# Program-order scheduling of PE, Activation and DVE across the row-product, feed-forward and closing stages

A Trainium2 kernel in Tile, reviewed for correctness before it was run.

## The reference

~~~python
import math
import jax, jax.numpy as jnp
from jax import lax
import numpy as np
D_MODEL = 2048
BATCH = 1
SEQ = 256
DEPTH = 1
HEAD_DIM = 128
A_Q_HEADS = 8
A_KV_HEADS = 2
A_GROUP = A_Q_HEADS // A_KV_HEADS
A_HALF_WINDOW = 128
A_BLOCK = 128
B_PATTERNS = ((128, 1), (512, 4), (2048, 16))
B_N_GROUPS = len(B_PATTERNS)
B_HEADS_PER_GROUP = 4
B_HEADS = B_N_GROUPS * B_HEADS_PER_GROUP
B_BLOCK = 64
N_BUCKETS = 32
MAX_DISTANCE = 1024
N_BIAS_HEADS = A_Q_HEADS + B_HEADS
A_Q_W = A_Q_HEADS * HEAD_DIM
A_KV_W = A_KV_HEADS * HEAD_DIM
B_W = B_HEADS * HEAD_DIM
B_OUT_W = B_HEADS_PER_GROUP * HEAD_DIM
IN_PROJ_W = A_Q_W + 2 * A_KV_W + 3 * B_W + 2 * D_MODEL
D_FF = 11 * D_MODEL // 4
CONV_WIDTH = 3
PLE_DIM = 256
RMS_EPS = 1e-6
NEG_INF = -1e30
kernel_name = "hybrid_gated_window_dilated_encoder"
def rms_norm(x, g):
    xf = x.astype(jnp.float32)
    y = xf * lax.rsqrt(jnp.mean(xf * xf, axis=-1, keepdims=True) + RMS_EPS)
    return (y * g.astype(jnp.float32)).astype(x.dtype)
def t5_bucket(rel):
    half = N_BUCKETS // 2
    max_exact = half // 2
    n = jnp.abs(rel)
    side = jnp.where(rel > 0, half, 0)
    nf = jnp.maximum(n, 1).astype(jnp.float32)
    large = max_exact + (jnp.log(nf / max_exact) / math.log(MAX_DISTANCE / max_exact)
                         * (half - max_exact)).astype(jnp.int32)
    large = jnp.minimum(large, half - 1)
    return side + jnp.where(n < max_exact, n, large)
def band_bias(table, half_w, blk, dilation):
    rel = (jnp.arange(blk + 2 * half_w)[None, :] - half_w) - jnp.arange(blk)[:, None]
    b = table[t5_bucket(rel * dilation)]
    return jnp.transpose(b, (2, 0, 1))
def banded_attention(q, k, v, bias, half_w, blk, sink=None):
    n, hkv, g, L, hd = q.shape
    nb = -(-L // blk)
    lp = nb * blk
    kw = blk + 2 * half_w
    q = jnp.pad(q, ((0, 0), (0, 0), (0, 0), (0, lp - L), (0, 0)))
    pad_kv = ((0, 0), (0, 0), (half_w, lp - L + half_w), (0, 0))
    k = jnp.pad(k, pad_kv)
    v = jnp.pad(v, pad_kv)
    kidx = jnp.arange(nb)[:, None] * blk + jnp.arange(kw)[None, :]
    kb = jnp.take(k, kidx, axis=2)
    vb = jnp.take(v, kidx, axis=2)
    qb = q.reshape(n, hkv, g, nb, blk, hd)
    s = jnp.einsum('nhgbqd,nhbkd->nhgbqk', qb, kb).astype(jnp.float32) * (hd ** -0.5)
    s = s + bias[None, :, :, None].astype(jnp.float32)
    kpos = (kidx - half_w)[:, None, :]
    qpos = (jnp.arange(nb)[:, None] * blk + jnp.arange(blk)[None, :])[:, :, None]
    valid = (jnp.abs(kpos - qpos) <= half_w) & (kpos >= 0) & (kpos < L)
    s = jnp.where(valid, s, NEG_INF)
    m = jnp.max(s, axis=-1)
    if sink is not None:
        sk = sink.astype(jnp.float32)[None, :, :, None, None]
        m = jnp.maximum(m, sk)
    pexp = jnp.exp(s - m[..., None])
    denom = jnp.sum(pexp, axis=-1)
    if sink is not None:
        denom = denom + jnp.exp(sk - m)
    out = jnp.einsum('nhgbqk,nhbkd->nhgbqd', pexp.astype(v.dtype), vb).astype(jnp.float32)
    out = (out / denom[..., None]).astype(v.dtype)
    lse = m + jnp.log(denom)
    out = out.reshape(n, hkv, g, lp, hd)[:, :, :, :L]
    lse = lse.reshape(n, hkv, g, lp)[:, :, :, :L]
    return out, lse
def windowed_gqa(q, k, v, table, sink):
    b, s, _ = q.shape
    q = q.reshape(b, s, A_KV_HEADS, A_GROUP, HEAD_DIM).transpose(0, 2, 3, 1, 4)
    k = k.reshape(b, s, A_KV_HEADS, HEAD_DIM).transpose(0, 2, 1, 3)
    v = v.reshape(b, s, A_KV_HEADS, HEAD_DIM).transpose(0, 2, 1, 3)
    bias = band_bias(table[:, :A_Q_HEADS], A_HALF_WINDOW, A_BLOCK, 1).reshape(
        A_KV_HEADS, A_GROUP, A_BLOCK, A_BLOCK + 2 * A_HALF_WINDOW)
    out, _ = banded_attention(q, k, v, bias, A_HALF_WINDOW, A_BLOCK,
                              sink.reshape(A_KV_HEADS, A_GROUP))
    return out.transpose(0, 3, 1, 2, 4).reshape(b, s, A_Q_W)
def to_residue(t, dil):
    b, s, h, hd = t.shape
    return t.reshape(b, s // dil, dil, h, hd).transpose(0, 2, 3, 1, 4).reshape(b * dil, h, s // dil, hd)
def dilated_attention(q, k, v, table):
    b, s, _ = q.shape
    hg = B_HEADS_PER_GROUP
    qg = q.reshape(b, s, B_N_GROUPS, hg, HEAD_DIM)
    kg = k.reshape(b, s, B_N_GROUPS, hg, HEAD_DIM)
    vg = v.reshape(b, s, B_N_GROUPS, hg, HEAD_DIM)
    outs = []
    lses = []
    for gi, (window, dil) in enumerate(B_PATTERNS):
        half = window // (2 * dil)
        L = s // dil
        h0 = A_Q_HEADS + gi * hg
        bias = band_bias(table[:, h0:h0 + hg], half, B_BLOCK, dil)[:, None]
        o, lse = banded_attention(to_residue(qg[:, :, gi], dil)[:, :, None],
                                  to_residue(kg[:, :, gi], dil),
                                  to_residue(vg[:, :, gi], dil), bias, half, B_BLOCK)
        outs.append(o[:, :, 0].reshape(b, dil, hg, L, HEAD_DIM).transpose(0, 3, 1, 2, 4).reshape(b, s, hg, HEAD_DIM))
        lses.append(lse[:, :, 0].reshape(b, dil, hg, L).transpose(0, 3, 1, 2).reshape(b, s, hg))
    alpha = jax.nn.softmax(jnp.stack(lses, axis=0), axis=0)
    y = jnp.sum(alpha[..., None] * jnp.stack(outs, axis=0).astype(jnp.float32), axis=0)
    return y.astype(q.dtype).reshape(b, s, B_OUT_W)
def dwconv_centred(t, w, bias):
    pad = CONV_WIDTH // 2
    s = t.shape[1]
    tp = jnp.pad(t, ((0, 0), (pad, pad), (0, 0)))
    acc = tp[:, 0:s] * w[0]
    for j in range(1, CONV_WIDTH):
        acc = acc + tp[:, j:j + s] * w[j]
    return acc + bias
def setup_inputs(seed: int = 0) -> dict:
    key = jax.random.key(seed)
    ks = jax.random.split(key, 20)
    f32 = jnp.float32
    def nrm(k, shape, scale):
        return jax.random.normal(k, shape, f32) * scale
    def gain(k, shape):
        return 1.0 + 0.05 * jax.random.normal(k, shape, f32)
    return {
        "x": nrm(ks[0], (BATCH, SEQ, D_MODEL), 1.0),
        "p": nrm(ks[1], (DEPTH, BATCH, SEQ, PLE_DIM), 1.0),
        "rel_bias_table": nrm(ks[2], (N_BUCKETS, N_BIAS_HEADS), 0.5),
        "attn_norm": gain(ks[3], (DEPTH, D_MODEL)),
        "w_in": nrm(ks[4], (DEPTH, D_MODEL, IN_PROJ_W), D_MODEL ** -0.5),
        "sink_a": nrm(ks[5], (DEPTH, A_Q_HEADS), 0.5),
        "w_branch_a": nrm(ks[6], (DEPTH, A_Q_W, D_MODEL), A_Q_W ** -0.5),
        "w_branch_b": nrm(ks[7], (DEPTH, B_OUT_W, D_MODEL), B_OUT_W ** -0.5),
        "w_out": nrm(ks[8], (DEPTH, D_MODEL, D_MODEL), D_MODEL ** -0.5),
        "ffn_norm": gain(ks[9], (DEPTH, D_MODEL)),
        "w_ffn_gate": nrm(ks[10], (DEPTH, D_MODEL, D_FF), D_MODEL ** -0.5),
        "w_ffn_up": nrm(ks[11], (DEPTH, D_MODEL, D_FF), D_MODEL ** -0.5),
        "conv_w": nrm(ks[12], (DEPTH, CONV_WIDTH, D_FF), CONV_WIDTH ** -0.5),
        "conv_b": nrm(ks[13], (DEPTH, D_FF), 0.02),
        "w_ffn_down": nrm(ks[14], (DEPTH, D_FF, D_MODEL), D_FF ** -0.5),
        "ple_norm": gain(ks[15], (DEPTH, D_MODEL)),
        "w_ple_gate": nrm(ks[16], (DEPTH, D_MODEL, D_MODEL), D_MODEL ** -0.5),
        "w_ple_proj": nrm(ks[17], (DEPTH, PLE_DIM, D_MODEL), PLE_DIM ** -0.5),
        "final_norm": gain(ks[18], (D_MODEL,)),
    }
def reference(x, p, rel_bias_table, attn_norm, w_in, sink_a, w_branch_a, w_branch_b, w_out,
              ffn_norm, w_ffn_gate, w_ffn_up, conv_w, conv_b, w_ffn_down,
              ple_norm, w_ple_gate, w_ple_proj, final_norm):
    split_points = np.cumsum([A_Q_W, A_KV_W, A_KV_W, B_W, B_W, B_W, D_MODEL]).tolist()
    for i in range(DEPTH):
        h = rms_norm(x, attn_norm[i])
        proj = h @ w_in[i]
        qa, ka, va, qb, kb, vb, ga, gb = jnp.split(proj, split_points, axis=-1)
        ya = windowed_gqa(qa, ka, va, rel_bias_table, sink_a[i])
        yb = dilated_attention(qb, kb, vb, rel_bias_table)
        merged = jax.nn.sigmoid(ga) * (ya @ w_branch_a[i]) + jax.nn.sigmoid(gb) * (yb @ w_branch_b[i])
        x = x + merged @ w_out[i]
        hf = rms_norm(x, ffn_norm[i])
        g = dwconv_centred(hf @ w_ffn_gate[i], conv_w[i], conv_b[i])
        x = x + (jax.nn.gelu(g) * (hf @ w_ffn_up[i])) @ w_ffn_down[i]
        gate_p = jax.nn.sigmoid(rms_norm(x, ple_norm[i]) @ w_ple_gate[i])
        x = x + gate_p * (p[i] @ w_ple_proj[i])
    return rms_norm(x, final_norm)
_drawn_inputs = setup_inputs
def setup_inputs(seed=0):
    import zlib
    import numpy as np
    out = dict(_drawn_inputs(seed))
    spreads = {}
    factors = {'attn_norm': 6.223, 'sink_a': 8.0, 'conv_b': 25.226, 'ple_norm': 54.928, 'ffn_norm': 6.725}
    for name, (base, spread) in spreads.items():
        noise = np.random.default_rng([zlib.crc32(name.encode()), seed]).standard_normal(out[name].shape)
        drawn = base * np.exp(spread * noise) if base else spread * noise
        out[name] = __import__('jax').numpy.asarray(drawn.astype(out[name].dtype))
    for name, factor in factors.items():
        out[name] = (out[name] * factor).astype(out[name].dtype)
    return out
~~~

## The kernel before

This version deadlocked:

~~~text
DeadlockException: Deadlock detected!
Tile bank_10946 (needed by I-10947, InstMatmult from kernel.py::831) is waiting for a slot of tag 'b7' of pool 'ps' (bufs=1); all of that tag's slots are held by bank_10934.
If the tiles on a line above must be live at the same time, raise bufs= for their tag or give some of them another tag.
  line 1149, in kernel: with tile.TileContext(nc) as tc:
~~~

Parts that the change does not touch are left out, as marked.

~~~python
import math
from collections import deque
from contextlib import ExitStack
from functools import partial
import numpy as np
import concourse.bass as bass
import concourse.tile as tile
from concourse import mybir
from concourse._compat import with_exitstack
F32 = mybir.dt.float32
FR = mybir.dt.float32r
AF = mybir.ActivationFunctionType
ALU = mybir.AluOpType
AX = mybir.AxisListType
P = 128
T = 256
D = 2048
KC = D // P
HD = 128
QH, KVH = 8, 2
GRP = QH // KVH
HALF_A = 128
PATTERNS = ((128, 1), (512, 4), (2048, 16))
NG, HG = 3, 4
BH = NG * HG
NH = QH + BH
NBUCK = 32
MAXD = 1024
FF = 11 * D // 4
FC = FF // P
FHALF = FC // 2
EPS = 1e-6
NEG = -1e30
SCALE = HD ** -0.5
PIECE = 16
SUB = 8
AW = 3 * P
BW = T + 1
HALVES = [slice(t * P, (t + 1) * P) for t in range(2)]
TWINS = [slice(t, T, 2) for t in range(2)]
GELU_C = math.sqrt(2.0 / math.pi)
QA, KA, VA = 0, 8, 10
QB, KB, VB = 12, 24, 36
GA, GB = 48, 64
# ... lines 45 to 74 left out
FIRST = 7
START = FIRST + 1
WARM = 8
JOINT = 4
LAG = 2
JOINED = 2
WIDE = 2 * T
_JOBS = _plan()
NA = len(_JOBS)
ALT = "ZsZZsZZs"
GATES = ("sssssYYs", "YsYYsYYs", "YsYYsYYs", "YsYYsYYs")
OUTS = ("ZsZZsZZs", "ZZsZZsZs")
DOWN = ("YYsYsYsYsYs", "ZsZZsZsZsZs")
ORDER = {"D1": (0, 2, 1, 3, 5, 4, 6, 7)}
# ... lines 89 to 142 left out
_PIECES, _STAGES = _pieces()
_NPIECES = len(_PIECES)
# ... lines 145 to 158 left out
_UNITS, _UNITS_OF = _unit_list()
_FBLOCKS = [(u, o) for p, (kind, _) in enumerate(_PIECES) if kind == "f" for u in _UNITS_OF[p]
            for o in range(_UNITS[u][2] - _UNITS[u][1])]
_LAST_OF = {u: o for u, o in _FBLOCKS}
_EARLY = [0] + list(np.cumsum([_LAST_OF[u] + 1 for u in range(40)]))
STORE = {"w": 40, "v": 16}
RAW = 64
@with_exitstack
def _encoder(ctx: ExitStack, tc, xt, pt, xrow, cols, gainrow, table, onehot, mask, ident_in, wts, out):
    nc = tc.nc
    const = ctx.enter_context(tc.tile_pool(name="const", bufs=1))
    wpool = ctx.enter_context(tc.tile_pool(name="wpool", bufs=1))
    big = ctx.enter_context(tc.tile_pool(name="big", bufs=1))
    dram = ctx.enter_context(tc.tile_pool(name="dram", bufs=1, space=bass.MemoryType.DRAM))
    ps = ctx.enter_context(tc.tile_pool(name="ps", bufs=1, space=bass.MemoryType.PSUM))
    sc = ctx.enter_context(tc.tile_pool(name="sc", bufs=2))
    BANK = {"M2": 0, "M3": 1, "M4": 2, "M1": 3, "M7": 4, "M5": 5, "M6": 6, "P22": 7}
    RING = {"acc": (0, 1, 2), "sp": (3, 4), "pt": (5, 6), "misc": (7,), "e": (0, 1, 2, 3, 5, 6, 4)}
    turns = {"acc": 1}
    def bank(which, *shape):
# ... lines 179 to 184 left out
        return ps.tile(list(shape) or [P, 2 * T], F32, name="bank", tag="b%d" % which, bufs=1)
    def view(a, offset, *dims):
        return bass.AP(tensor=a.tensor, offset=a.offset + offset, ap=[a.ap[0], *([step, n] for step, n in dims)])
    flat = big.tile([P, KC + KC * T], F32, name="x", tag="R1")
    x = flat[:, KC:].rearrange("p (k t) -> p k t", t=T)
    cl = const.tile([P, 3 * KC + 4 * FC + QH], F32, name="cl")
    nc.scalar.dma_start(flat[:, :KC + T], xt[:, :KC + T])
    ident = const.tile([P, P], F32, name="ident")
    ones = const.tile([P, P], F32, name="ones")
    nc.vector.memset(ones, 1.0)
    mhalf = const.tile([P, 4], F32, name="mhalf")
    nc.vector.memset(mhalf, -0.5)
    warm = const.tile([P, 4], F32, name="warm")
# ... lines 198 to 210 left out
    rawt = wpool.tile([P, RAW * P], F32, name="raw")
# ... lines 212 to 214 left out
    def extend(which, pool):
        store[which] = [pool.tile([P, STORE[which] * P], FR, name=which + half) for half in ("h", "l")]
# ... lines 217 to 249 left out
    def sum_ahead(p):
        z = _PIECES[p][0] == "Z"
        ahead[p] = dram.tile([P, (1 + z) * WIDE], F32, name="ahead%d" % p)
# ... lines 253 to 467 left out
    def gather(acc, scale=1.0, u=None, keep=lambda ins: ins):
        t = sc.tile([P, T], F32, name="t")
        keep(nc.scalar.activation(t, acc[:, T:], AF.Copy, scale=scale))
        if u is None:
            u = sc.tile([P, T], F32, name="u")
# ... lines 473 to 489 left out
    def root(s, n):
        v = sc.tile([P, n], F32, name="rv")
        nc.vector.tensor_scalar(v, s, 1.0 / D, EPS, op0=ALU.mult, op1=ALU.add)
        r = sc.tile([P, n], F32, name="rr", bufs=4)
        nc.gpsimd.tensor_tensor(r, v, mhalf[:, :n], op=ALU.pow)
        return r
    def diagonal(r):
        dg = sc.tile([P, T], F32, name="rdg", bufs=1)
# ... lines 498 to 500 left out
    def spread(key, dg):
        b = bank("misc", P, T)
        nc.tensor.matmul(b, ones, dg, start=True, stop=True)
        rt[key] = sc.tile([P, T], F32, name="rms", bufs=1)
# ... lines 505 to 527 left out
    ap_ = att.enter_context(tc.tile_pool(name="att", bufs=2))
    ya = big.tile([P, QH, 2 * T], FR, name="ya")
    yb = {}
    hs = big.tile([P, KC, 2 * T], FR, name="hs", tag="R0")
    tot = ap_.tile([P, T], F32, name="tot", bufs=1)
    oh = ap_.tile([NBUCK, 2 * T], F32, name="oh", tag="near", bufs=1)
    mk = ap_.tile([NH, 2 * T], F32, name="mk", tag="s1", bufs=2)
    tb = ap_.tile([NBUCK, NH], F32, name="tb", tag="k", bufs=7)
# ... lines 536 to 555 left out
    squares = ap_.tile([P, 4, T], F32, name="squares", tag="s3", bufs=1)
    def square(c):
        q = ap_.tile([P, 4, T], F32, name="sq4", tag="v%d" % (2 + c % 2 * 2), bufs=1) if c else squares
# ... lines 559 to 577 left out
    def first_gather(i):
        firsts[i] = gather(firsts[i], SCALE if _JOBS[i][0] == "q" else 1.0,
                           ap_.tile([P, T], F32, name="first", tag="k", bufs=7), keep)
# ... lines 581 to 590 left out
    rows = ap_.tile([NH, 2 * T], F32, name="rows", tag="s1", bufs=2)
    keep(nc.vector.tensor_tensor(rows, b, mk, op=ALU.add))
    hold = dram.tile([NH, 2 * T], F32, name="hold")
    nc.sync.dma_start(hold, rows)
    hb = big.tile([P, QH * AW + BH * BW], F32, name="hb", tag="R1")
# ... lines 596 to 614 left out
    def scores(heads, y):
        n = len(heads)
        wide = T if n == 1 else 2 * T
        s = ap_.tile([P, 2, wide], F32, name="s", tag="s%d" % n, bufs=2 if n == 1 else 1)
# ... lines 619 to 633 left out
        mx = ap_.tile([P, 2], F32, name="mx")
        nc.vector.tensor_reduce(mx, s, axis=AX.X, op=ALU.max)
        nm = ap_.tile([P, 2], F32, name="nm")
# ... lines 637 to 641 left out
        den = ap_.tile([P, 2], F32, name="den")
        for t in range(2):
            nc.scalar.activation(s[:, t, :], s[:, t, :], AF.Exp, bias=nm[:, t:t + 1], accum_out=den[:, t:t + 1])
        if n == 1:
            es = ap_.tile([P, 2], F32, name="es")
            nc.scalar.activation(es, nm, AF.Exp, bias=sk)
            nc.vector.tensor_tensor(den, den, es, op=ALU.add)
        rd = ap_.tile([P, 32], F32, name="rd")
# ... lines 650 to 653 left out
    def turn(s):
        n = s.shape[-1] // P
        near = ap_.tile([P, 2, 2, T], FR, name="near", bufs=1)
        far = ap_.tile([P, 2, T], F32, name="far", bufs=1) if n > 2 else None
# ... lines 658 to 668 left out
    def values(w, heads, y):
# ... lines 670 to 677 left out
        if y >= QH:
            yb[y - QH] = big.tile([P, 2 * T], FR, name="yb", tag="yb%d" % (y - QH))
# ... lines 680 to 685 left out
        nc.scalar.activation(hi, ov, AF.Copy)
        nc.vector.tensor_tensor(lo, ov, hi.bitcast(F32), op=ALU.subtract)
    def attend(i, heads, y):
        def first():
            s = scores(heads, y)
            def second():
                w = turn(s)
                at((i + 3, 4), values, w, heads, y)
            at((i + 2, 11 if len(heads) == 1 else 12), second)
        at((i + 1, 9), first)
    def after(job, i, acc, u=None):
        kind, n = job[0], job[1]
        if kind == "v":
            near = n[0] < KVH + HG
            for e, h in enumerate(n):
                vs[h] = []
            w = len(n) * P
            if near:
                v = ap_.tile([P, 2, 2, w], FR, name="v", tag="v%d" % len(n), bufs=1)
            else:
                j = (n[0] - KVH) % HG
                v = [big.tile([P, 2, T], F32, name="vf", tag="yb%d" % (j + i)) for i in range(2)]
            for t in range(2):
                c = t if near else 2 + t
                a, r = acc[t][:, :w], rc[0][:, c:c + 1]
                if near:
                    nc.scalar.activation(v[:, t, 0], a, AF.Copy, scale=r)
                    nc.vector.scalar_tensor_tensor(v[:, t, 1], a, r, v[:, t, 0].bitcast(F32),
                                                   op0=ALU.mult, op1=ALU.subtract)
                else:
                    for i in range(2):
                        nc.scalar.activation(v[i][:, t], a[:, i * T:(i + 1) * T], AF.Copy, scale=r)
                for e, h in enumerate(n):
                    c = slice(e * P, (e + 1) * P)
                    vs[h].append((v[:, t, 0, c], v[:, t, 1, c]) if near else
                                 v[e // 2][:, t, e % 2 * P:(e % 2 + 1) * P])
            return
        u = u or gather(acc, SCALE if kind == "q" else 1.0)
        near = n < (QH if kind == "q" else KVH) + HG
        if near:
            r = ap_.tile([P, 2 * T], FR, name=kind + "f", bufs=4 if kind == "q" else 2)
            nc.vector.tensor_tensor(u, u, rt[0], op=ALU.mult)
            if kind == "k":
                halves(r, u)
            elif n < QH:
                halves(r, u[:, ::-1])
            else:
                for c in (0, T):
                    o = paired(r[:, c:c + T], True)
                    if c == 0:
                        nc.scalar.activation(o, pairs(u), AF.Copy)
                    else:
                        nc.vector.tensor_tensor(o, pairs(u), paired(r.bitcast(F32), True), op=ALU.subtract)
        else:
            r = ap_.tile([P, T], F32, name=kind, bufs=4 if kind == "q" else 7)
            nc.vector.tensor_tensor(paired(r, kind == "q"), pairs(u), pairs(rt[0]), op=ALU.mult)
        if kind == "k":
            ks[n] = r
            return
        qs[n] = r
        if n < QH:
            attend(max(i, n + START), [(n, n // GRP)], n)
        elif (n - QH) // HG == NG - 1:
            j = (n - QH) % HG
            attend(i, [(QH + g * HG + j, KVH + g * HG + j) for g in range(NG)], QH + j)
    def summed(*stages):
        return [p for stage in stages for p in _STAGES[stage] if _PIECES[p][0] in "ZY"]
    slots = [(i, k) for i in range(FIRST + 1, NA)
             for k in (range(0, KC, KC // len(_JOBS[i][1])) if _JOBS[i][0] == "v" else (0,))]
    spread_sums(summed("B0", "B1", "B2", "B3", "D0"), slots)
    spread_sums(summed("D1"), [("B%d" % j, i, 0) for j in range(4) for i in range(8)])
    for i, job in enumerate(_JOBS):
        kind, n = job[:2]
        if i < FIRST:
            if i >= 2:
                first_gather(i)
            continue
        if i == FIRST:
            rms([(FIRST, 4), (FIRST, 10)], tot, 0, HALVES + TWINS)
            for c, (h0, h) in enumerate([(0, 4), (4, 4), (8, 4), (12, 4), (16, 4)]):
                at(((FIRST, 8), (START + 1, 8), (START + 3, 8), (START + 5, 8), (START + 7, 8))[c], bias, h0, h)
        if kind == "v":
            acc = value_product(i, n[0] >= KVH + HG, len(n))
        else:
            acc = product(i, lambda k: hs[:, k, :], KC, "acc")
        if i == FIRST:
            for e in range(FIRST):
                late = max(e - KVH, 0)
                at((START + late, 5 if late else 13), after, _JOBS[e], START, None, firsts[e])
            at((START, 13), after, job, START, acc)
        else:
            after(job, i, acc)
    held["out"] = "M1"
    cut = [slice(n * WIDE, (n + 1) * WIDE) for n in range(4)]
    def open_tok():
        att.close()
        held["tok"] = ctx.enter_context(tc.tile_pool(name="tok", bufs=1))
        extend("v", held["tok"])
    def outputs():
        held["c"] = [held["tok"].tile([P, 2 * WIDE], F32, name="c", tag="c%d" % (t + 1)) for t in range(2)]
        return held["c"]
    def row_sums(stage, last, finish):
        names = ("M2", "M3", "M4", "P22")
        def first():
            c = outputs()
            a = held["accs"]
            nc.scalar.activation(c[0][:, cut[0]], a["M1"], AF.Copy)
            nc.vector.tensor_tensor(c[0][:, cut[1]], c[0][:, cut[0]], a["M6"], op=ALU.subtract)
            nc.vector.tensor_tensor(c[1][:, cut[0]], a["M7"], c[0][:, cut[1]], op=ALU.add)
            nc.vector.tensor_tensor(c[0][:, cut[1]], a["M5"], c[0][:, cut[1]], op=ALU.subtract)
            nc.vector.tensor_tensor(c[1][:, cut[1]], a["M5"], c[1][:, cut[0]], op=ALU.subtract)
        def end(t, n):
            finish(t, n, held["accs"][names[2 * t + n]])
        at((stage, last, 0), first)
        for t in range(2):
            for n in range(2):
                at((stage, last, 2 * (2 * t + n + 1)), end, t, n)
    def quads(stage, moving, combos, finish):
        last = len(_STAGES[stage]) - 1
        row_sums(stage, last, finish)
        quad_stage(stage, moving, combos)
        run_due(stage, last, 8)
    def sums_of(u, tag, s=None):
        tok = held["tok"]
        f = tok.tile([P, 4, P], F32, name="cmb")
        x11, x21, x12, x22 = (u[:, k, t * P:(t + 1) * P] for k in range(2) for t in range(2))
        nc.vector.tensor_tensor(f[:, 0], x21, x22, op=ALU.subtract)
        nc.vector.tensor_tensor(f[:, 2], x11, x21, op=ALU.subtract)
        nc.vector.tensor_tensor(f[:, 1], x11, f[:, 0], op=ALU.subtract)
        nc.vector.tensor_tensor(f[:, 3], x12, f[:, 1], op=ALU.subtract)
        if s is None:
            s = tok.tile([P, 2, 4, P], FR, name="S", tag="S%d" % tag if tag < 5 else "act2")
        nc.scalar.activation(s[:, 0], f, AF.Copy)
        nc.vector.tensor_tensor(s[:, 1], f, s[:, 0].bitcast(F32), op=ALU.subtract)
        return s
    combos, ends = {}, {}
    def combine(key, m, pair, tag):
        u = held["tok"].tile([P, 2, T], F32, name="pair", bufs=2)
        both = m[:, 2 * pair:2 * pair + 2].bitcast(F32)
        nc.vector.tensor_tensor(u, both[:, :, :T], both[:, :, T:], op=ALU.add)
        combos[key, pair] = sums_of(u, tag)
    def turn_back(which, pair, dst, src, scale):
        p = bank(which, P, 2, T)
        for k in range(2):
            for t in range(2):
                nc.tensor.transpose(p[:, k, t * P:(t + 1) * P], src(t)[:, k * P:(k + 1) * P], ident)
        if scale is None:
            d = dst[:, 2 * pair:2 * pair + 2]
            nc.scalar.activation(d[:, :, :T], p, AF.Copy, scale=0.5)
            nc.vector.scalar_tensor_tensor(d[:, :, T:], p, 0.5, d[:, :, :T].bitcast(F32),
                                           op0=ALU.mult, op1=ALU.subtract)
        else:
            for k in range(2):
                gained(dst[:, 2 * pair + k, :], p[:, k], gain(scale, 2 * pair + k))
    def merged_pair(which, pair, c):
        turn_back(which, pair, held["merged"], lambda t: c[t][:, pair % 2 * T:(pair % 2 + 1) * T], None)
    def merged_turns(stage, j, c):
        for i, when in enumerate(((stage, 0, 3), (stage, 1, 1))):
            at(when, merged_pair, "P22", 2 * j + i, c)
    def halved(r):
        h = sc.tile([P, 2], F32, name="rh", bufs=1)
        nc.vector.tensor_scalar(h, r[:, :2], 0.5, None, op0=ALU.mult)
        return h
    at(("B0", 3, 0), open_tok)
    for i, when, tag in ((5, (3, 6), 2), (6, (4, 5), 3), (0, (5, 5), 0), (2, (6, 5), 1), (3, (7, 2), 5)):
        at(("B0", *when), combine, "hs", hs, i, tag)
    rh = halved(rc[0])
    def load_rows(n):
        if n == 0:
            held["rows"] = big.tile([P, 2, D], F32, name="xr", tag="ya")
        keep(nc.sync.dma_start(held["rows"][:, :, cut[n]], xrow[:, :, cut[n]]))
    for n in range(2):
        at(("bb3", 0, 4 * n), load_rows, n)
    in_order = lambda *engines: tc.manual_schedule(engines={getattr(mybir.EngineType, e) for e in engines})
    ordered = ctx.enter_context(ExitStack())
    for j in range(4):
        def gated(t, n, a):
            c = held["c"][t][:, cut[n]]
            nc.vector.tensor_tensor(c, a, c, op=ALU.add)
            a = c
            nc.scalar.activation(c, a, AF.Tanh, scale=rh[:, t:t + 1])
        if j == 1:
            ordered.enter_context(in_order("PE"))
            at(("ba1", 0, 0), combine, "merged", held["merged"], 0, 4)
        if j == 3:
            at(("B3", 2, 4), combine, "merged", held["merged"], 2, 0)
            at(("B3", 4, 4), combine, "merged", held["merged"], 3, 1)
            at(("B3", 7, 4), combine, "merged", held["merged"], 5, 5)
        quads("B%d" % j, lambda k: hs[:, k, :], lambda i: combos["hs", i], gated)
        if j == 0:
            held["merged"] = big.tile([P, KC, 2 * T], FR, name="merged", tag="R1")
        c = held["c"]
        for half, (stage, y, names) in enumerate((("ba%d" % j, lambda k: ya[:, k, :], ("M1", "M6")), ("bb%d" % j, yb.get, ("M7", "M5")))):
            accs = wide_stage(stage, y, names)
            for t in range(2):
                m = c[t][:, cut[half]]
                nc.vector.scalar_tensor_tensor(m, m, 1.0, accs[t], op0=ALU.add, op1=ALU.mult)
                if half:
                    nc.vector.tensor_tensor(c[t][:, cut[0]], c[t][:, cut[0]], m, op=ALU.add)
        merged_turns("B%d" % (j + 1) if j < 3 else "D0", j, c)
    xr = held["rows"]
    def residual(stage, s, moving, key, square):
        wide = slice(2 * s * WIDE, 2 * (s + 1) * WIDE)
        def finish(t, n, a):
            r = xr[:, t, cut[2 * s + n]]
            nc.vector.tensor_tensor(r, r, a, op=ALU.add)
            if n:
                nc.vector.tensor_tensor(xr[:, t, wide], xr[:, t, wide], held["c"][t], op=ALU.add)
            if n and square:
                nc.scalar.activation(held["c"][t], xr[:, t, wide], AF.Square,
                                     accum_out=held["ssq"][:, s, t:t + 1])
        quads(stage, moving, lambda i: combos[key, i], finish)
    def rows_pair(which, pair, dst, scale):
        turn_back(which, pair, dst, lambda t: xr[:, t, pair * T:(pair + 1) * T], scale)
    def rows_root():
        q = sc.tile([P, 2], F32, name="rs", bufs=1)
        nc.vector.tensor_tensor(q, held["ssq"][:, 0], held["ssq"][:, 1], op=ALU.add)
        return root(q, 2)
    for n in range(2):
        at(("D0", n, 0), load_rows, 2 + n)
    at(("D0", 2, 4), combine, "merged", held["merged"], 6, 2)
    held["ssq"] = sc.tile([P, 2, 2], F32, name="ssq", bufs=1)
    residual("D0", 0, lambda k: held["merged"][:, k, :], "merged", True)
    hf = big.tile([P, KC, 2 * T], FR, name="hf", tag="R0")
    for pair, when in enumerate((("D1", 0, 6), ("D1", 1, 3))):
        at(when, rows_pair, "P22", pair, hf, 1)
    residual("D1", 1, lambda k: held["merged"][:, k, :], "merged", True)
    for pair, (k, which) in enumerate(((0, "M2"), (1, "M3"), (2, "M4"), (4, "P22"), (5, "M2"), (8, "M3"))):
        at(("E0", k), rows_pair, which, 2 + pair, hf, 1)
    def norm_columns():
        at(("E0", 13), spread, 1, diagonal(rows_root()))
    at(("E0", 8), norm_columns)
    def activation_row(k):
        place = held["act"][k % FHALF // 2]
        return place[k % 2] if isinstance(place, list) else place[:, k % 2, :]
    def places(half):
        tok, found = held["tok"], {}
        seven = [i for i, c in enumerate(DOWN[half]) if c != "s"]
        eight = [i for i, c in enumerate(DOWN[half]) if c == "s"]
        act = big.tile([P, 2 * D * 2], FR, name="act", tag="R1")
        at_ = 0
        for i in seven[2:]:
            d = act[:, at_:at_ + 14 * P].rearrange("p (c b t) -> p c b t", c=2, t=P)
            found[i] = lambda d=d: (d[:, :, :3], d[:, :, 3:])
            at_ += 14 * P
        for i in eight[:-4]:
            d = act[:, at_:at_ + 4 * T].rearrange("p (k t) -> p k t", k=2)
            found[i] = lambda d=d: d
            at_ += 4 * T
        assert at_ <= 4 * D
        for j, i in enumerate(seven[:2]):
            found[i] = lambda j=j: (tok.tile([P, 2, 3, P], FR, name="ends", tag="S%d" % (2 + j)),
                                    tok.tile([P, 2, 4, P], FR, name="S", tag="S%d" % j))
        for j, i in enumerate(eight[-4:]):
            if j < 2:
                found[i] = lambda j=j: [big.tile([P, 2 * T], FR, name="act1", tag="yb%d" % (2 * j + k)) for k in range(2)]
            else:
                found[i] = lambda j=j: tok.tile([P, 2, 2 * T], FR, name="act1", tag=("S4", "act2")[j - 2])
        return found
    def both(a):
        return view(a, 0, (0, 2), (1, T))
    def mlp(kind, n, acc):
        tok, k = held["tok"], n % 2
        if kind == "g":
            if k == 0:
                held["gate"] = tok.tile([P, 2, 2, T], F32, name="gw", tag="c%d" % (n // 2 % 2 + 1))
            g, c = (held["gate"][:, i] for i in range(2))
            gather(acc, u=g[:, k])
            if k == 0:
                return
            nc.vector.tensor_tensor(g, g, both(rt[1]), op=ALU.mult)
            for i in range(2):
                f = n - 1 + i
                nc.scalar.activation(c[:, i], g[:, i], AF.Identity, scale=tap(1, f), bias=tap(3, f))
                nc.vector.scalar_tensor_tensor(c[:, i, 1:], g[:, i, :-1], tap(0, f), c[:, i, 1:],
                                               op0=ALU.mult, op1=ALU.add)
                nc.vector.scalar_tensor_tensor(c[:, i, :-1], g[:, i, 1:], tap(2, f), c[:, i, :-1],
                                               op0=ALU.mult, op1=ALU.add)
            nc.scalar.activation(g, c, AF.Square, scale=math.sqrt(0.044715))
            nc.vector.scalar_tensor_tensor(g, g, 1.0, c, op0=ALU.add, op1=ALU.mult)
            nc.scalar.activation(g, g, AF.Tanh, scale=GELU_C)
            nc.vector.scalar_tensor_tensor(c, g, 1.0, c, op0=ALU.add, op1=ALU.mult)
            held["gelu", n] = c
        else:
            if k == 0:
                held["pair"] = tok.tile([P, 2, T], F32, name="pair", bufs=2)
            u = held["pair"]
            gather(acc, u=u[:, k])
            if k == 0:
                return
            nc.vector.scalar_tensor_tensor(u, u, 0.5, both(rt[1]), op0=ALU.mult, op1=ALU.mult)
            nc.vector.tensor_tensor(u, u, held.pop(("gelu", n)), op=ALU.mult)
            pair = n % FHALF // 2
            place = held["act"][pair] = held["places"][pair]()
            if isinstance(place, list):
                for i in range(2):
                    halves(place[i], u[:, i])
                return
            if DOWN[half][pair] == "s":
                nc.scalar.activation(place[:, :, :T], u, AF.Copy)
                nc.vector.tensor_tensor(place[:, :, T:], u, place[:, :, :T].bitcast(F32), op=ALU.subtract)
                return
            x, y = place
            for b, k, t0, t1 in ((0, 0, 0, P), (1, 1, 0, T)):
                o = x[:, :, b:b + (t1 - t0) // P]
                v = u[:, k, t0:t1].rearrange("p (b t) -> p b t", t=P)
                nc.scalar.activation(o[:, 0], v, AF.Copy)
                nc.vector.tensor_tensor(o[:, 1], v, o[:, 0].bitcast(F32), op=ALU.subtract)
            combos["act", pair] = sums_of(u, None, y)
            for j in range(2):
                ends["F%d%d" % (half, j), pair] = [(x[:, 0, b], x[:, 1, b]) for b in range(3)]
    ph_, pl_ = [], []
    def load_last():
        held["pr"] = held["tok"].tile([P, 2, T], F32, name="pair", bufs=2)
        keep(nc.sync.dma_start(held["pr"], pt))
    def split_last():
        for k in range(2):
            ph_.append(sc.tile([P, T], FR, name="t"))
            pl_.append(sc.tile([P, T], FR, name="u"))
            nc.scalar.activation(ph_[k], held["pr"][:, k], AF.Copy)
            nc.vector.tensor_tensor(pl_[k], held["pr"][:, k], ph_[k].bitcast(F32), op=ALU.subtract)
    for half in range(2):
        held["act"], held["places"] = {}, places(half)
        jobs = _ffn(half)
        joint = 0 if half else JOINT
        stage = "E%d" % half
        accs = [bank(which) for which in ("M1", "M5", "M6", "M7")[:joint]]
        if joint:
            products(stage, lambda k: hf[:, k, :], KC, accs)
        for (kind, n), a in zip(jobs, accs):
            mlp(kind, n, a)
        turns["e"] = 5 if half else 2
        spread_sums(summed("F10", "F11") + summed("G0")[3:] if half else summed("F00", "F01") + summed("G0")[:3],
                    [(stage, i, 0) for i in range(1, len(jobs) - joint)])
        for i, (kind, n) in enumerate(jobs[joint:]):
            run_due(stage, i, 0)
            mlp(kind, n, product(stage, lambda k: hf[:, k, :], KC, "e"))
        if half:
            at(("F10", 2, 0), load_last)
            at(("F10", 9, 0), split_last)
            held["ssq"] = sc.tile([P, 2, 2], F32, name="ssq", bufs=1)
        residual("F%d0" % half, 0, activation_row, "act", half)
        if half:
            pl = big.tile([P, KC, 2 * T], FR, name="pl", tag="R0")
            for pair, when in enumerate((("F11", 0, 6), ("F11", 1, 2), ("F11", 1, 5), ("F11", 2, 1))):
                at(when, rows_pair, "P22", pair, pl, 2)
            at(("F11", 2, 4), combine, "pl", pl, 0, 0)
            at(("F11", 4, 4), combine, "pl", pl, 2, 1)
        residual("F%d1" % half, 1, activation_row, "act", half)
    last = big.tile([P, 6 * 2 * WIDE], F32, name="last", tag="R1")
    ph = last[:, :2 * D].rearrange("p (t c) -> p t c", t=2)
    gains = last[:, 2 * D:]
    at(("G2", 0, 0), lambda: keep(nc.sync.dma_start(gains, gainrow)))
    for pair, which in enumerate(("M2", "M3", "M4", "P22")):
        at(("pp0", 0, 4 + pair), rows_pair, which, 4 + pair, pl, 2)
    def ple_root():
        held["rp"] = halved(rows_root())
    at(("pp1", 0, 0), ple_root)
    at(("pp1", 0, 4), combine, "pl", pl, 3, 2)
    at(("G2", 0, 2), combine, "pl", pl, 5, 3)
    at(("G2", 1, 2), combine, "pl", pl, 6, 4)
    names = ("M1", "M6", "M7", "M5")
    class Rows:
        def __init__(self, k):
            self.k = k
        def __getitem__(self, i):
            c = i[1]
            h = (ph_, pl_)[c.start >= T][self.k]
            return h[:, c.start % T:c.start % T + P]
    for s in range(2):
        def project(t, n, a):
            nc.scalar.activation(ph[:, t, cut[2 * s + n]], a, AF.Copy, scale=0.5)
        for e in range(4):
            at(("pp%d" % s, 0, 2 * e + 2), lambda e: project(e // 2, e % 2, held["accs"][names[e]]), e)
        quad_stage("pp%d" % s, Rows, tags=names)
        run_due("pp%d" % s, 0, 8)
    ssq = sc.tile([P, 2, 5], F32, name="ssq3", bufs=1)
    def ple(t, n, a, c):
        r = xr[:, t, cut[n]]
        nc.scalar.activation(c, a, AF.Tanh, scale=held["rp"][:, t:t + 1])
        nc.vector.scalar_tensor_tensor(c, c, 1.0, ph[:, t, cut[n]], op0=ALU.add, op1=ALU.mult)
        nc.vector.tensor_tensor(r, r, c, op=ALU.add)
        nc.scalar.activation(c, r, AF.Square, accum_out=ssq[:, t, n:n + 1])
        nc.vector.tensor_tensor(r, r, gains[:, cut[n]], op=ALU.mult)
    def first_rows(t, n, a):
        c = held["c"][t][:, cut[n]]
        nc.vector.tensor_tensor(c, a, c, op=ALU.add)
        ple(t, n, c, c)
    c = outputs()
    for a, t in zip(wide_stage("G2", lambda k: pl[:, k, :], ("M2", "M4")), range(2)):
        ple(t, 2, a, c[t][:, cut[0]])
    quads("G0", lambda k: pl[:, k, :], lambda i: combos["pl", i], first_rows)
    c = outputs()
    accs = wide_stage("G3", lambda k: pl[:, k, :], ("M5", "M6"), 2)
    known = sc.tile([P, 2], F32, name="known", bufs=1)
    nc.vector.tensor_reduce(known, ssq[:, :, :3], axis=AX.X, op=ALU.add)
    nc.vector.tensor_scalar(known, known, D * EPS, None, op0=ALU.add)
    for t in range(2):
        for h in range(2):
            cols = slice(3 * WIDE + h * T, 3 * WIDE + (h + 1) * T)
            u, r = c[t][:, WIDE + h * T:WIDE + (h + 1) * T], xr[:, t, cols]
            nc.scalar.activation(u, accs[t][:, h * T:(h + 1) * T], AF.Tanh, scale=held["rp"][:, t:t + 1])
            nc.vector.scalar_tensor_tensor(u, u, 1.0, ph[:, t, cols], op0=ALU.add, op1=ALU.mult)
            nc.vector.tensor_tensor(r, r, u, op=ALU.add)
            nc.scalar.activation(u, r, AF.Square, accum_out=ssq[:, t, 3 + h:4 + h])
        v = sc.tile([P, 1], F32, name="v3")
        nc.vector.tensor_tensor(known[:, t:t + 1], known[:, t:t + 1], ssq[:, t, 3:4], op=ALU.add)
        nc.vector.tensor_scalar(v, ssq[:, t, 4:], known[:, t:t + 1], 1.0 / D, op0=ALU.add, op1=ALU.mult)
        r = sc.tile([P, 1], F32, name="r3")
        nc.gpsimd.tensor_tensor(r, v, mhalf[:, :1], op=ALU.pow)
        nc.vector.tensor_tensor(xr[:, t, cut[3]], xr[:, t, cut[3]], gains[:, cut[3]], op=ALU.mult)
        for n in range(4):
            row = xr[:, t, cut[n]]
            if n == 1:
                nc.scalar.activation(row, row, AF.Copy, scale=r)
            else:
                nc.vector.tensor_scalar(row, row, r, None, op0=ALU.mult)
            (nc.scalar if n % 2 else nc.sync).dma_start(out[:, t, cut[n]], row)
    assert not due and not made and state["unit"] == len(_UNITS), (due, made)
def _layout(inputs):
    f = np.float32
    w = {n: np.asarray(inputs[n])[0] for n in ("w_in", "w_branch_a", "w_branch_b", "w_out", "w_ffn_gate",
                                                "w_ffn_up", "w_ffn_down", "w_ple_gate", "w_ple_proj")}
    wts = np.empty((_NPIECES, P, PIECE * P), f)
    for i, (kind, items) in enumerate(_PIECES):
        if kind == "f":
            cols = [w[name][k * P:(k + 1) * P, n * P:(n + 1) * P] for name, k, n in items]
        else:
            cols = [w[name][k * P:(k + 1) * P, n:n + WIDE] for (name, n), k in items]
        wts[i] = np.concatenate(cols, axis=1)
    feats = lambda a: np.asarray(a).reshape(-1, P).T
    xt = np.asarray(inputs["x"])[0].T.reshape(KC, P, T).transpose(1, 0, 2)
    xt = np.concatenate([feats(inputs["attn_norm"][0]), xt.reshape(P, KC * T)], axis=1)
    xrow = np.asarray(inputs["x"])[0].reshape(2, P, D).transpose(1, 0, 2)
    pt = np.asarray(inputs["p"])[0, 0].T.reshape(2, P, T).transpose(1, 0, 2)
    cw = np.asarray(inputs["conv_w"])[0]
    cols = np.concatenate(
        [feats(inputs["ffn_norm"][0]), feats(inputs["ple_norm"][0]),
         feats(inputs["final_norm"]), feats(cw[0]), feats(cw[1]), feats(cw[2]), feats(inputs["conv_b"][0]),
         np.broadcast_to(np.asarray(inputs["sink_a"])[0], (P, QH))], axis=1)
    gainrow = np.broadcast_to(np.asarray(inputs["final_norm"]), (P, D))
    rel = np.arange(2 * T) - (T - 1)
    onehot = (np.arange(NBUCK)[:, None] == _bucket(rel)[None, :]).astype(f)
    mask = np.zeros((NH, 2 * T), f)
    mask[:QH] = np.where(np.abs(rel) <= HALF_A, 0.0, NEG)
    for g, (window, dil) in enumerate(PATTERNS):
        ok = (rel % dil == 0) & (np.abs(rel) <= window // (2 * dil) * dil)
        mask[QH + g * HG:QH + (g + 1) * HG] = np.where(ok, 0.0, NEG)
    return {
        "xt": xt, "pt": pt, "xrow": xrow, "cols": cols, "gainrow": gainrow,
        "table": np.asarray(inputs["rel_bias_table"]), "onehot": onehot,
        "mask": mask, "ident": np.eye(P, dtype=f), "wts": wts,
    }
def kernel(**inputs):
    import concourse.bacc as bacc
    from concourse.bass_utils import run_bass_kernel_spmd as run
    nc = bacc.Bacc("TRN2", target_bir_lowering=False, num_devices=1, dynamic_dma_scratch_size=1024)
    arrays, args = {}, []
    for name, a in _layout(inputs).items():
        a = np.ascontiguousarray(a)
        arrays[f"in_{name}"] = a
        args.append(nc.dram_tensor(f"in_{name}", a.shape, mybir.dt.from_np(a.dtype), kind="ExternalInput").ap())
    args.append(nc.dram_tensor("out_0", (P, 2, D), F32, kind="ExternalOutput").ap())
    with tile.TileContext(nc) as tc:
        _encoder(tc, *args)
    r = run(nc, [arrays], core_ids=[0])
    o = np.asarray(r.results[0]["out_0"])
    return np.ascontiguousarray(o.transpose(1, 0, 2).reshape(T, D))[None]
~~~

## The change

The previous build ended in a slot deadlock on PSUM tag `b7` with only PE held to program order. This version holds Activation and DVE to program order as well during the row-product stages: the gates from `B1`, the branch and output products, both halves of the down projection, and the `pp` products. It returns to PE alone for the `E` stages and the closing `G` stages. The aim is that PSUM evacuations and weight preparation are issued in the order written, so that banks come free when the next matmul needs them, while the feed-forward stages keep freedom on the other engines.

~~~diff
--- before.py
+++ after.py
@@ -864,9 +864,9 @@
             nc.vector.tensor_tensor(c, a, c, op=ALU.add)
             a = c
             nc.scalar.activation(c, a, AF.Tanh, scale=rh[:, t:t + 1])
         if j == 1:
-            ordered.enter_context(in_order("PE"))
+            ordered.enter_context(in_order("PE", "Activation", "DVE"))
             at(("ba1", 0, 0), combine, "merged", held["merged"], 0, 4)
         if j == 3:
             at(("B3", 2, 4), combine, "merged", held["merged"], 2, 0)
             at(("B3", 4, 4), combine, "merged", held["merged"], 3, 1)
@@ -1004,8 +1004,10 @@
             pl_.append(sc.tile([P, T], FR, name="u"))
             nc.scalar.activation(ph_[k], held["pr"][:, k], AF.Copy)
             nc.vector.tensor_tensor(pl_[k], held["pr"][:, k], ph_[k].bitcast(F32), op=ALU.subtract)
     for half in range(2):
+        ordered.close()
+        ordered.enter_context(in_order("PE"))
         held["act"], held["places"] = {}, places(half)
         jobs = _ffn(half)
         joint = 0 if half else JOINT
         stage = "E%d" % half
@@ -1023,8 +1025,10 @@
         if half:
             at(("F10", 2, 0), load_last)
             at(("F10", 9, 0), split_last)
             held["ssq"] = sc.tile([P, 2, 2], F32, name="ssq", bufs=1)
+        ordered.close()
+        ordered.enter_context(in_order("PE", "Activation", "DVE"))
         residual("F%d0" % half, 0, activation_row, "act", half)
         if half:
             pl = big.tile([P, KC, 2 * T], FR, name="pl", tag="R0")
             for pair, when in enumerate((("F11", 0, 6), ("F11", 1, 2), ("F11", 1, 5), ("F11", 2, 1))):
@@ -1058,8 +1062,10 @@
         for e in range(4):
             at(("pp%d" % s, 0, 2 * e + 2), lambda e: project(e // 2, e % 2, held["accs"][names[e]]), e)
         quad_stage("pp%d" % s, Rows, tags=names)
         run_due("pp%d" % s, 0, 8)
+    ordered.close()
+    ordered.enter_context(in_order("PE"))
     ssq = sc.tile([P, 2, 5], F32, name="ssq3", bufs=1)
     def ple(t, n, a, c):
         r = xr[:, t, cut[n]]
         nc.scalar.activation(c, a, AF.Tanh, scale=held["rp"][:, t:t + 1])
~~~

## The check

The check is the build for the chip, then a run in the instruction-level simulator with its race detector on. The run must end, and the outputs must be finite and agree with the reference within bounds. The ways it can end:

A. it passes
B. a data race: two accesses to the same memory (SBUF, PSUM or DRAM) that nothing orders, a PSUM bank conflict among them
C. a semaphore race: a wait that different increments can meet, or an increment or clear that is not ordered with a wait and can change what the wait sees
D. deadlock or hang: instructions wait on each other for ever, whether the build finds the cycle, the simulator stops, or the run times out
E. NaN or inf turns up in an output or on the way
F. wrong values: finite, but they differ from the reference by more than the check allows
G. a read of memory that was never written or still holds another tile's data, or an access out of bounds
H. the build refuses the kernel: no space, an operand or instruction that the hardware rules do not allow, or a check of the builder such as low-precision accumulation
I. the chip stops the program with an error

## The review, before the run

The change edits only scheduling scopes. No operand, tile, tag, `bufs` value, `at(...)` time or arithmetic differs. The first question is therefore whether the earlier cycle is gone.

**The earlier cycle.** Counting back from the hunk header, line 831 is `nc.tensor.transpose(p[:, k, ...` in `turn_back`. Tag `b7` is `BANK["P22"]`, which has one slot. The report has one line: `bank_10946` waits and `bank_10934` holds.

Take the earliest unscheduled instruction in program order. Its data dependencies and its in-order predecessors all come earlier, so they are scheduled. Only a slot can block it, and the report names only one slot wait, I-10947. So everything before I-10947 was scheduled, and `bank_10934` must have an access later in the program than I-10947.

A `turn_back` bank is read out at once, inside `turn_back` itself. The holder therefore looks like an open `P22` accumulator, which `row_sums` reads only at the end of its stage.

**Where this is.** A rough instruction count puts id 10934 near `F10`/`F11`: about 3400 to the end of attention, 2300 for B and D, 2000 for each E stage and 400 for each F stage. `F11` schedules `rows_pair` on `"P22"` at (0,6), (1,2), (1,5) and (2,1).

`DOWN[1]` is `"ZsZZsZsZsZs"`, so piece 1 is an ordinary eight-product piece. `row_sums` adds M1, M5, M6 and M7 combinations onto M2, M3, M4 and P22. P22 thus appears to receive only the lower-right products of `s` pieces, and its first write falls in piece 1. The transposes at (2,1), and perhaps those at (1,5), then come after that write, while later `s` pieces still accumulate into P22. Three steps of three matmuls plus one two-instruction weight split make 11 instructions, which matches the id gap of 12. `quad_stage` is not shown, so the exact step is inferred.

`D1` supports this reading. `OUTS[1]` places two `Z` pieces first, and the P22 turns of `D1` at (0,6) and (1,3) fall inside them. The gate and `D0` turns use (0,3) and (1,1), before or early in the `s` piece. `F11` does not start with two `Z` pieces.

**Effect of the change.** `ordered.enter_context(in_order("PE", "Activation", "DVE"))` precedes `F10` and stays open through `F11` and `pp1`. PE is still in program order there. The transposes cannot start until P22 is released. P22 cannot be released until later matmuls run, and those sit behind the transposes on PE. Ordering two more engines adds edges and removes none. The close and re-enter points lie at the `E`, `F` and `G` boundaries, so they do not separate the two tiles.

**Checked and found safe**
- `R0`: `hs`, `hf`, `pl` succeed one another. `hf` is last read in `E1`, before `pl` is first written.
- `R1`: `flat` (which holds `x`), `hb`, `merged`, two `act` tiles, then `last`. Each predecessor's last reader is earlier in the code.
- `xr` takes tag `ya` at `bb3`, after the `ba3` reads of `ya`.
- `ph_`/`pl_` fill the two slots each of `t` and `u` from `F10`. `gather` is not called from there on in the code shown.
- `S0`, the target of `combine("pl", 0)` at (2,4) of `F11`, belongs to piece 0, already used. `S1`, the target at (4,4), belongs to piece 2.
- `ordered` is closed and reused as an `ExitStack`, which is legal. The scope entered at `j == 1` is closed at the top of the `half` loop.
- Semaphores are generated by Tile, and there are no hand-written counts.
- Numerics and shapes are untouched.

The place that deserves least trust is the list of `F11` times for `rows_pair` on `P22`, set against an open P22 accumulator with PE in order. A repair would move those turns before P22's first write, or reorder the `F11` pieces. The build should stop at the same kind of cycle, possibly earlier if the added order exposes another.

A 5%, B 1%, C 0.5%, D 91%, E 0.5%, F 0.5%, G 0.5%, H 0.5%, I 0.5%.
Forecast: D

## The result

The version deadlocked.

~~~text
DeadlockException: Deadlock detected!
Tile last_11318 (needed by I-11462, InstDMACopy from kernel.py::1042) is waiting for a slot of tag 'R1' of pool 'big' (bufs=1); all of that tag's slots are held by act_8266.
Tile bank_10958 (needed by I-10959, InstMatmult from kernel.py::831) is waiting for a slot of tag 'b7' of pool 'ps' (bufs=1); all of that tag's slots are held by bank_10946.
If the tiles on a line above must be live at the same time, raise bufs= for their tag or give some of them another tag.
  line 1155, in kernel: with tile.TileContext(nc) as tc:
~~~

## The repair

A later version passed the same check. Against the failing version:

~~~diff
--- before.py
+++ after.py
@@ -78,19 +78,19 @@
 JOINT = 4
 LAG = 2
 JOINED = 2
 WIDE = 2 * T
 _JOBS = _plan()
 NA = len(_JOBS)
 ALT = "ZsZZsZZs"
 GATES = ("sssssYYs", "YsYYsYYs", "YsYYsYYs", "YsYYsYYs")
 OUTS = ("ZsZZsZZs", "ZZsZZsZs")
-DOWN = ("YYsYsYsYsYs", "ZsZZsZsZsZs")
+DOWN = ("YYsYsYsYsYs", "ZZsZsZsZsZs")
 ORDER = {"D1": (0, 2, 1, 3, 5, 4, 6, 7)}
 def _ffn(half):
     jobs = []
     for f in range(FHALF + LAG):
         if f < FHALF:
             jobs.append(("g", half * FHALF + f))
         if f >= LAG:
             jobs.append(("u", half * FHALF + f - LAG))
     return jobs
~~~

## Why

**The fault.** It lies between the piece order `DOWN = ("YYsYsYsYsYs", "ZsZZsZsZsZs")` and the turn times `(("F11", 0, 6), ("F11", 1, 2), ("F11", 1, 5), ("F11", 2, 1))`, which run `at(when, rows_pair, "P22", pair, pl, 2)`. The `P22` accumulator and the turns both use tag `b7`, since `BANK` gives `"P22": 7`, and `ps` has one slot per tag.

`P22` is also an accumulator of every stage run through `quads`. `row_sums` reads it through `names = ("M2", "M3", "M4", "P22")`, and its last entry runs at step 8 of the stage's last piece. The code of `quad_stage` is left out. The M1, M5, M6 and M7 combinations in `row_sums` suggest that only an `s` piece writes `P22` directly. In `DOWN[1]` the first `s` is piece 1.

**Order of events.** In code order the holder comes first: the `P22` accumulator, opened in piece 1 of `F11`. The waiter comes next: a transpose of `turn_back` (line 831) into a new `b7` tile. After it come the remaining `F11` matmuls into the accumulator, and last the reads in `row_sums`.

The transpose waits for the slot. The slot returns only after the reads at the end of the stage. Those reads wait for matmuls that stand behind the transpose on PE, which `in_order("PE", "Activation", "DVE")` keeps in program order. That is the cycle.

**The two messages.** The first run names `bank_10934` as holder and `bank_10946` as waiter. This run names `bank_10946` and `bank_10958`. Both numbers moved by 12 and the gap stayed 12, so this is most likely the same pair renumbered; on that reading `bank_10946` is not the same tile in both runs. The change added ordering on two more engines and removed none from PE there.

The `R1` line is a consequence. `act` is written before `F10`, and `last` follows it in the code. The DMA into `last` at line 1042 waits for `act` to be released, and the remaining readers of `act` are matmuls stuck behind the transposes.

**The repair.** It changes only `DOWN[1]`, to `"ZZsZsZsZsZs"`. There are still six `Z` and five `s`, but the first `s` is now piece 2. The turns at (0,6), (1,2) and (1,5) fall in `Z` pieces. The turn at (2,1) falls at step 1 of the first `s` piece.

That is the position one of the `D0` turns already has: (1,1) with `OUTS[0]` equal to `"ZsZZsZZs"`. It appears to lie before `P22`'s first write. The slot is then free for every turn, so the repair cures the order rather than silencing a check. `places` is built from `DOWN` and follows it; the weight layout is built from `_PIECES`, whose code is left out.

The `ordered.close()` and `ordered.enter_context(...)` lines of the change are still in the passing version. The ordering they add on Activation and DVE did not cure this cycle, and the earlier run met a cycle on the same tag without it.

**Not settled.** The evidence does not say whether the waiter is the turn at (1,2), (1,5) or (2,1). It does not say why the numbers moved by 12, or why the `R1` line is missing from the first run. Moving the turn times instead of the pieces is not run.

## On a chip

Nothing reaches a chip, because the build stops with the exception. If the same order were issued by hand, with the same wait for the bank, PE would be expected to hang: the Trainium skill's page "TensorE: Matmul & The Clock Gate" says that matmuls stay in program order, so those that finish the accumulator could not pass the waiting transpose. This rests on that page and the code, and is not run.

## The review in hindsight

The review was right in the letter and in the cause. The deciding step was to place holder and waiter in code order: a `turn_back` bank is "read out at once", so the holder had to be an open `P22` accumulator read only at the end of its stage. It then read `DOWN[1]` against the four `F11` times and against `D1`, where two `Z` pieces come first.

The second deciding step was "Ordering two more engines adds edges and removes none", which closed off the change as a cure. Of the repairs it listed, "reorder the `F11` pieces" is the one that was made.

The count "Three steps of three matmuls plus one two-instruction weight split make 11 instructions" remains an inference. No run shown confirms it, and it does not identify which turn waits. The `R1` line of the message was not foreseen, but it agrees with the reader order the review gave for `act` and `last`.

## What to carry to other kernels

Where a one-slot PSUM bank serves both as an accumulator and as scratch, list each timed scratch use against the accumulator's first write and last read, with the engine's program order in between. Repeat that check for every stage whose piece pattern differs, because times that suit one pattern can fall after the first write in another. When every link of a slot cycle is a data dependency, a slot wait or the program order of an engine already held, ordering further engines removes none of those links; here the same tag deadlocked again, and a change to the order of the work cured it.
